# A change to a kernel

A Trainium2 kernel in raw Bass. Each change is traced through the code before it is run; then its result is given, and at the end why.

## The inputs

From the reference program:

~~~python
D_MODEL = 1024
BATCH = 1
SEQ = 256
DEPTH = 2
CHUNK = 64
Q_BLOCK = 128
MLA_HEADS = 8
MLA_NOPE = 64
MLA_ROPE = 32
MLA_V = 64
MLA_Q_RANK = 256
MLA_KV_RANK = 128
ROPE_THETA = 10000.0
CONV_GROUPS = 4
CONV_GROUP_WIDTH = 64
CONV_CH = CONV_GROUPS * CONV_GROUP_WIDTH
CONV_WIDTH = 3
SB_HEADS = 4
SB_HEAD_DIM = 64
SB_WIDTH = SB_HEADS * SB_HEAD_DIM
D_MIX = MLA_HEADS * MLA_V + CONV_CH + SB_WIDTH
IN_SIZES = (MLA_Q_RANK, MLA_KV_RANK, MLA_ROPE,
            CONV_CH, CONV_CH, CONV_CH,
            SB_WIDTH, SB_WIDTH, SB_WIDTH)
IN_COLS = sum(IN_SIZES)
IN_SPLITS = tuple(int(v) for v in np.cumsum(IN_SIZES)[:-1])
PEER_HEADS = 8
PEER_N_KEYS = 128
PEER_N_EXPERTS = PEER_N_KEYS * PEER_N_KEYS
PEER_D_KEY = 256
PEER_HALF = PEER_D_KEY // 2
PEER_TOPK = 16
PEER_TOKEN_BLOCK = 128
LN_EPS = 1e-5
RMS_EPS = 1e-6
DEEPNORM_ALPHA = (2.0 * DEPTH) ** 0.25
DEEPNORM_BETA = (8.0 * DEPTH) ** -0.25
NEG_INF = -1e30
GRID_W = 64
CTX_LEN = 256
HEAD_DIM = 64
N_Q_HEADS = 8
def setup_inputs(seed=0):
    out = dict(first_inputs(seed))
    for name, value in second_inputs(seed + 1).items():
        if name != "x":
            out[name + "_2"] = value
    return out
def setup_inputs(seed=0):
    import zlib
    import numpy as np
    out = dict(_drawn_inputs(seed))
    spreads = {}
    factors = {'q_norm_g': 8.0,
     'kv_norm_g': 8.0,
     'norm_pre_mix_2': 2.801,
     'norm_post_mix_2': 2.749,
     'norm_post_ffn_2': 2.94,
     'sink_2': 64.0}
    for name, (base, spread) in spreads.items():
        noise = np.random.default_rng([zlib.crc32(name.encode()), seed]).standard_normal(out[name].shape)
        drawn = base * np.exp(spread * noise) if base else spread * noise
        out[name] = __import__('jax').numpy.asarray(drawn.astype(out[name].dtype))
    for name, factor in factors.items():
        out[name] = (out[name] * factor).astype(out[name].dtype)
    return out
~~~

## The kernel

This version passes the check below. Parts that the changes do not touch are left out, as marked.

~~~python
import itertools
import math
from contextlib import ExitStack
import numpy as np
import concourse.bass as bass
from concourse import mybir
P = 128
D = 1024
DC = D // P
S = 256
NT = S // P
LAYERS = 2
ALPHA = (2.0 * LAYERS) ** 0.25
LN_EPS, RMS_EPS = 1e-5, 1e-6
H1, NOPE, ROPE, VD = 8, 64, 32, 64
QK = NOPE + ROPE
QR, KVR = 256, 128
RH = ROPE // 2
CW = 256
SBH, SBD = 4, 64
IN1 = QR + KVR + ROPE + 3 * CW + 3 * SBH * SBD
LAT = QR + KVR + ROPE
KEYS, TOPK, PH = 128, 16, 8
SETS = 2 * PH
PICKS = PH * TOPK
EXPERTS = KEYS * KEYS
H2, HD, KVH = 8, 64, 2
AW = H2 * HD
FW = 512
FF = 2816
NF = FF // P
MODC = 32
CONST = {}
# ... lines 34 to 39 left out
NCONST = _at
def constants():
    c = np.zeros((P, NCONST), np.float32)
    def put(name, a):
        lo, hi = CONST[name]
        c[:, lo:hi] = np.asarray(a, np.float32).reshape(P, hi - lo)
# ... lines 46 to 70 left out
    put("invf", np.tile(np.float32(10000.0) ** (-np.arange(RH, dtype=np.float32) / RH), (P, 1)))
    put("iota", np.tile(np.arange(TOPK), (P, 1)))
# ... lines 73 to 76 left out
def network(nc, d, out):
    f32, u32, i32, bf16 = mybir.dt.float32, mybir.dt.uint32, mybir.dt.int32, mybir.dt.bfloat16
    ALU, ACT, AX = mybir.AluOpType, mybir.ActivationFunctionType, mybir.AxisListType
    ctx = ExitStack()
    with ctx:
        ctx.enter_context(nc.allow_non_contiguous_dma(reason="small vectors and column blocks of weights"))
        def sb(name, shape, dt=f32):
            return ctx.enter_context(nc.sbuf_tensor(name, shape, dt))
        def sem(name):
            return ctx.enter_context(nc.semaphore(name))
        NW, WC = 3, 2048
        WIDE = 36
        NS = 9
        NR = NS - 3
        K_ = sb("consts", [P, NCONST])
        X = sb("X", [P, NT, D])
        XC = sb("XC", [P, NT, D])
        XN = sb("XN", [P, NT, D])
        HT = sb("HT", [P, DC, S])
        HN = sb("HN", [P, D])
        W = sb("W", [P, NW, WC])
        RING = sb("RING", [P, NR, D])
        ACC = sb("ACC", [P, D])
        JUNK = ACC[:, :].bitcast(bf16).rearrange("p (e n) -> p e n", e=2)
        GA = sb("GA", [P, 5, D])
        ROWT = sb("ROWT", [P, 2, 512])
        ROWS = sb("ROWS", [P, 2, D])
        COLV = sb("COLV", [P, 5, P])
        CACT = sb("CACT", [P, DC, 32])
        CR = sb("CR", [P, 3, MODC])
        MC = sb("MC", [P, 4, MODC])
# ... lines 108 to 111 left out
        COS = sb("COS", [P, NT, RH])
        SIN = sb("SIN", [P, NT, RH])
        ST6 = sb("ST6", [P, NT, 2, 6])
        ST4 = sb("ST4", [P, NT, 4, 6])
        MV = sb("MV", [P, NT, 2])
        MV2 = sb("MV2", [P, NT, 2, 2])
        VE = sb("VE", [P, NT, 2])
        SD = sb("SD", [P, NT, 2])
        RSD = sb("RSD", [P, NT, 2])
# ... lines 121 to 123 left out
        SINK = sb("SINK", [P, 2, 8])
        SE = sb("SE", [P, NT, 8])
        EX = sb("EX", [P, NT, PICKS], u32)
        GW = sb("GW", [P, NT, PICKS])
        PS8 = sb("PS8", [P, PH])
        ACTS = sb("ACTS", [P, PICKS])
        POS = sb("POS", [P, NT], i32)
        WK = sb("WORK", [P, 16384])
        def const(name):
            lo, hi = CONST[name]
            return K_[:, lo:hi]
        ident = const("ident")
        def carve(at, n):
            return WK[:, at:at + n]
        ANG = carve(13312, 4 * NT * RH).rearrange("p (v t n) -> p v t n", v=4, t=NT)
        CIN = carve(0, 5 * P).rearrange("p (s c) -> p s c", s=5)
# ... lines 140 to 145 left out
        QL = carve(4096, NT * LAT).rearrange("p (t n) -> p t n", t=NT)
        KT1 = carve(6144, 2048).rearrange("p (h s) -> p h s", h=H1)
        PT1 = carve(8192, 3072)
        ZS, SP = carve(8192, 1536), carve(9728, 1536)
        ES = carve(11264, 1536)
        CB = carve(12800, 512).rearrange("p (j s) -> p j s", j=2)
        CC = carve(6912, 512).rearrange("p (j s) -> p j s", j=2)
        UU = carve(7424, 2 * (S + 2)).rearrange("p (j s) -> p j s", j=2)
        SQT = carve(14208, 512).rearrange("p (j s) -> p j s", j=2)
        SKZ = carve(14720, 1024).rearrange("p (h s) -> p h s", h=SBH)
        SV = carve(15744, 512).rearrange("p (t n) -> p t n", t=NT)
        RT = carve(13568, 640)
        LNQ = carve(6144, NT * (QR + KVR)).rearrange("p (t n) -> p t n", t=NT)
        LTT = carve(12800, 3 * S).rearrange("p (c s) -> p c s", c=3)
        GROUPS = 4
        GHEADS, GSETS, GP = PH // GROUPS, SETS // GROUPS, PICKS // GROUPS
        PQ = carve(0, 4096).rearrange("p (u s) -> p u s", u=SETS)
        SS = {(l, t): carve(at, 2048).rearrange("p (u n) -> p u n", u=SETS)
              for l, t, at in ((0, 0, 4096), (0, 1, 0), (1, 0, 8320), (1, 1, 8320))}
        TM = carve(10368, GHEADS * 256)
        CD = carve(10880, GHEADS * 256)
        EQ = carve(11392, GP * TOPK)
        SKN = carve(12288, 2048).rearrange("p (h e n) -> p h e n", h=PH, e=2)
        SKT = XN[:, :, :].rearrange("p t n -> p (t n)").rearrange("p (u n) -> p u n", u=SETS)
        TV = carve(12416, GSETS * TOPK).rearrange("p (u k) -> p u k", u=GSETS)
        TI = carve(12480, GSETS * TOPK).bitcast(u32).rearrange("p (u k) -> p u k", u=GSETS)
        TIF = carve(12544, GSETS * TOPK).rearrange("p (u k) -> p u k", u=GSETS)
        BV = carve(12608, GP).rearrange("p (h k) -> p h k", h=GHEADS)
        BP = carve(12640, GP).bitcast(u32).rearrange("p (h k) -> p h k", h=GHEADS)
        BQ = carve(12672, 2 * GP).bitcast(u32).rearrange("p (e k) -> p e k", e=2)
        BF = carve(12736, 2 * GP).rearrange("p (e k) -> p e k", e=2)
        EF = carve(12800, 2 * GP).rearrange("p (e k) -> p e k", e=2)
        V1B = carve(0, 1024).rearrange("p (t h n) -> p t h n", t=NT, h=H1)
        KT1B = carve(1024, 2048).rearrange("p (h s) -> p h s", h=H1)
        SKZB = carve(3072, 1024).rearrange("p (h s) -> p h s", h=SBH)
        SVB = carve(4096, 512).rearrange("p (t n) -> p t n", t=NT)
        UUB = carve(4608, 2 * (S + 2)).rearrange("p (j s) -> p j s", j=2)
        CBB = carve(5124, 256).rearrange("p (j s) -> p j s", j=2)
        CCB = carve(5380, 256).rearrange("p (j s) -> p j s", j=2)
        SQTB = carve(5636, 256).rearrange("p (j s) -> p j s", j=2)
        ZSB = carve(5892, 1024)
        QLB = carve(6916, LAT)
        LNQB = carve(7332, QR + KVR)
        LTTB = carve(7716, 3 * P).rearrange("p (c s) -> p c s", c=3)
        QT1B = carve(6916, 1024).rearrange("p (h s) -> p h s", h=H1)
        PQB = carve(5124, 2048).rearrange("p (u s) -> p u s", u=SETS)
        DIAG = carve(5124, 3072).rearrange("p (k n) -> p k n", k=24)
# ... lines 193 to 195 left out
        SKNB = carve(10368, 2048).rearrange("p (h e n) -> p h e n", h=PH, e=2)
        SLOT = [RING[:, s, :] for s in range(NR)] + [carve(16384 - (NS - s) * D, D) for s in range(NR, NS)]
        QKV = carve(0, 1536).rearrange("p (t n) -> p t n", t=NT)
        KZN = carve(1536, 1024).rearrange("p (t v n) -> p t v n", t=NT, v=4)
        QT2 = carve(2560, 1024).rearrange("p (c s) -> p c s", c=4)
        KTL = carve(3584, 1024).rearrange("p (v s) -> p v s", v=4)
        UF = carve(4608, 1024).rearrange("p (t n) -> p t n", t=NT)
        PF = carve(5632, 2048).rearrange("p (c n) -> p c n", c=4)
        MW = carve(7680, 1024).rearrange("p (c e n) -> p c e n", c=4, e=2)
# ... lines 205 to 214 left out
        SL = (S2_["l"], RING[:, 0:4, :].rearrange("p s n -> p (s n)").rearrange("p (h n) -> p h n", h=H2))
        DG = RING[:, 4, :].rearrange("p (e h n) -> p e h n", e=2, h=4)
        GU = carve(0, NF * S).rearrange("p (f s) -> p f s", f=NF)
        RB = 5
        BK = [ctx.enter_context(nc.psum_tensor(f"bank{i}", [P, 512], f32)) for i in range(RB)]
        OB = ctx.enter_context(nc.psum_tensor("obank", [P, 512], f32))
        HB = ctx.enter_context(nc.psum_tensor("hrows", [P, D], f32))
# ... lines 222 to 225 left out
        v_step, a_step = sem("v_step"), sem("a_step")
# ... lines 227 to 234 left out
        def gather(l, t, table, k):
            return ((l * NT + t) * 2 + table) * PICKS + k
        SHARED = [(0, 1), (1, 0)]
        BY_PE = {(0, 1): [78 + 3 * i for i in range(16)], (1, 0): [54 + 3 * i for i in range(24)]}
# ... lines 239 to 243 left out
        def given_back(g):
            who_, n_ = freed_by[g]
            return (slots_free, n_) if who_ == "V" else (slots_passed, n_)
        def vector_done(g):
            return sum(1 for w_, _ in freed_by[:g] if w_ == "V")
        def place(n):
            return n % (2 * NW) if n < WIDE else n % NW
        def landed(n):
            if n < WIDE:
                return w_landed[place(n)], 16 * (n // (2 * NW) + 1)
            return w_landed[place(n)], 16 * (WIDE // (2 * NW) + (n - WIDE) // NW + 1)
        def held_before(n):
            return n - 2 * NW if n < WIDE + NW else n - NW
        def mark(kind, p):
            if (kind, p) not in marks:
                marks[kind, p] = sem(f"{kind}_{p}")
            return marks[kind, p]
        banks, order = {}, []
        by_count = {"V": 0, "A": 0}
        def wait_full(eng, name):
            n = banks[name][0]
            eng.wait_ge(filled, n + 1)
            return BK[n % RB]
        def wait_empty(eng, *names):
            for name in names:
                _, by, count = banks[name]
                eng.wait_ge(emptied[by], count)
# ... lines 271 to 275 left out
        GATES = {("b0", 0): (0, 1), ("b1", 0): (3, 1), ("c0", 1): (0, 2), ("c0", 2): (3, 4), ("l1", 1): (3, 4)}
        FIRST, SECOND, GATE1, GATE2 = (0, 1, 2, 3), (4, 5, 6, 7), (8, 9), (10, 11)
        def group_column(q):
            return (q // 4) * 3 * D + (q % 4) * 512 if q < 8 else (2 * D, 5 * D)[(q - 8) // 2] + (q % 2) * 512
        def columns_order(groups):
            groups = list(groups)
            events = [("mr", groups[0])]
            for before, q in zip(groups, groups[1:]):
                events += [("mr", q), ("mc", before)]
            return events + [("mc", groups[-1])]
        block = ctx.enter_context(nc.Block())
        @block.tensor
        def _(pe):
            passed = [0]
            chunks = []
            def open_bank(name, by):
                n = len(order)
                if n >= RB:
                    wait_empty(pe, order[n - RB])
                by_count[by] += 1
                banks[name] = (n, by, by_count[by])
                order.append(name)
                return BK[n % RB]
            def weight(src):
                n = len(chunks)
                k, cols = src.shape[1], src.shape[2]
                at = place(n)
                room = W[:, at, :] if at < NW else RING[:, 2 * (at - NW):2 * (at - NW) + 2, :].rearrange("p s n -> p (s n)")
                view = room[:, 0:k * cols].rearrange("p (k c) -> p k c", k=k)
                e = {"src": src, "dst": view, "n": n, "free": None}
                chunks.append(e)
                stream.append(e)
                pe.wait_ge(*landed(n))
                return view
            def last_read(mm, closing):
                if closing:
                    mm.then_inc(filled, 1)
                    chunks[-1]["free"] = (filled, closing)
                else:
                    passed[0] += 1
                    mm.then_inc(w_passed, 1)
                    chunks[-1]["free"] = (w_passed, passed[0])
            def load(pairs, landed, after=None):
                stream.append({"pairs": pairs, "landed": landed, "after": after})
            nrows = [0]
            def load_rows(a, b):
                load([(ROWS[:, 0, :], a.partition_broadcast(P)), (ROWS[:, 1, :], b.partition_broadcast(P))],
                     rows_landed, (rows_read, nrows[0]) if nrows[0] else None)
                nrows[0] += 1
            def transposes(name, by, parts, rows=P):
                b = open_bank(name, by)
                for j, a in enumerate(parts):
                    mm = pe.transpose(b[0:rows, j * P:(j + 1) * P], a, ident)
                mm.then_inc(filled, 1)
            def cols_of(w_, c0, n, k=DC):
                return w_.rearrange("(k p) n -> p k n", p=P)[:, :, c0:c0 + n]
            def by_tokens(name, by, w, cols, hT, closing=True):
                b = open_bank(name, by)
                K = w.shape[1]
                for t in range(NT):
                    for k in range(K):
                        mm = pe.matmul(b[:, t * 256:t * 256 + cols], hT[:, k, t * P:(t + 1) * P], w[:, k, 0:cols],
                                       start=(k == 0), stop=(k == K - 1))
                last_read(mm, banks[name][0] + 1)
            def by_columns(name, by, w, hT):
                b = open_bank(name, by)
                for j in range(2):
                    for k in range(DC):
                        mm = pe.matmul(b[:, j * S:(j + 1) * S], w[:, k, j * P:(j + 1) * P], hT[:, k, :],
                                       start=(k == 0), stop=(k == DC - 1))
                last_read(mm, banks[name][0] + 1)
            def pace(g):
                if g is not None:
                    pe.wait_ge(slots_free, vector_done(g))
# ... lines 350 to 378 left out
            def modulated(p, i, ny, by="VA"):
                pe.wait_ge(mark("y", p), ny)
                for c2 in range(4):
                    transposes(("hT", p, i, c2), by[c2 % 2],
                               [XN[:, t, (2 * c2 + j) * P:(2 * c2 + j + 1) * P] for j in range(2) for t in range(NT)])
            def wait_hT(p, i):
                wait_empty(pe, *[("hT", p, i, c2) for c2 in range(4)])
# ... lines 386 to 390 left out
                def wch(c0, n):
                    return weight(win[:, :, c0:c0 + n])
# ... lines 393 to 509 left out
                def scores(t, i):
                    wait_empty(pe, ("pq", p, 2 * i), ("pq", p, 2 * i + 1), ("kk", p, i))
                    b = open_bank(("ps", p, t, i), "A")
                    for j in range(4):
                        mm = pe.matmul(b[:, j * P:(j + 1) * P], PQ[:, 4 * i + j, t * P:(t + 1) * P],
                                       SKT[:, 4 * i + j, :], start=True, stop=True)
                    mm.then_inc(filled, 1)
# ... lines 517 to 522 left out
            def by_halves(name, by, src, t, tokens, columns):
                b = open_bank(name, by)
                T = slice(t * P, (t + 1) * P)
# ... lines 526 to 539 left out
            def tile1(l, t):
                p, q = f"b{l}", (f"b{l}", t)
                aw = d["ada_w"][l]
                T = slice(t * P, (t + 1) * P)
                def lifted(i):
                    pe.wait_ge(mark("y", p), 2 * t + i + 1)
                    for hf in range(2):
                        transposes(("hT", q, i, hf), "A", [XN[:, t, (4 * hf + j) * P:(4 * hf + j + 1) * P] for j in range(4)])
                    wait_empty(pe, ("hT", q, i, 0), ("hT", q, i, 1))
# ... lines 549 to 641 left out
                def scores(i):
                    wait_empty(pe, ("pq", q, i), ("kk", q, i))
                    b = open_bank(("ps", p, t, i), "A")
                    for j in range(4):
                        mm = pe.matmul(b[:, j * P:(j + 1) * P], PQB[:, 4 * i + j, :], SKT[:, 4 * i + j, :],
                                       start=True, stop=True)
                    mm.then_inc(filled, 1)
# ... lines 649 to 668 left out
            def block2(p, l, who, kv_only=False):
                S2, PT2, WB = S2_[who], PT2_[who], WB_[who]
                V, VA = ("V", "VA") if who == "l" else ("A", "AA")
# ... lines 672 to 713 left out
                def fourier():
                    wait_empty(pe, *[("pf", p, c) for c in range(4)], ("mw", p, 0), ("mw", p, 1))
                    for i in range(2):
                        b = open_bank(("fo", p, i), "A")
                        for j in range(2):
                            c = 2 * i + j
                            pe.matmul(b[:, j * S:(j + 1) * S], MW[:, c, 0, :], PF[:, c, 0:S], start=True, stop=False)
                            mm = pe.matmul(b[:, j * S:(j + 1) * S], MW[:, c, 1, :], PF[:, c, S:2 * S],
                                           start=False, stop=True)
                        mm.then_inc(filled, 1)
# ... lines 724 to 738 left out
                        def values(c):
                            wait_empty(pe, ("pT", p, t, 2 * c), ("pT", p, t, 2 * c + 1))
                            g = slice((c // 2) * HD, (c // 2 + 1) * HD)
                            for k in range(4):
                                vals = QKV[:, k, 640:768][:, g] if k < 2 else (VC0, VC1)[l][:, k % 2, g]
                                for e in range(2):
                                    mm_ = pe.matmul(OB[rows[e], c * P:(c + 1) * P], vals, PT2[:, (2 * c + e) % 4, k, :],
                                                    start=(k == 0), stop=(k == 3))
                            return mm_
# ... lines 748 to 768 left out
                        def values(h):
                            wait_empty(pe, ("pT", p, t, h))
                            g = slice((h // 4) * HD, (h // 4 + 1) * HD)
                            for k in range(2):
                                mm_ = pe.matmul(OB[:, h * HD:(h + 1) * HD], PT2[:, h % 4, k, :], (VC0, VC1)[l][:, k, g],
                                                start=(k == 0), stop=(k == 1))
                            return mm_
# ... lines 776 to 916 left out
        MODS = {"b0": 0, "b1": 0, "c0": 1, "c1": 1, "l0": 2, "l1": 3}
        def stepper(eng, chain):
            n, last = {}, [None]
            def do(ins, s=chain):
                n[s.name] = n.get(s.name, 0) + 1
                ins.then_inc(s, 1)
                last[0] = (s, n[s.name])
            def settle():
                eng.wait_ge(*last[0])
            return do, settle, n
        def two(ap):
            return ap.rearrange("p (t n) -> p t n", t=2)
        @block.scalar
        def _(act):
            do, settle, n = stepper(act, a_step)
            A = act.activation
            def free(name, ins):
                do(ins, emptied["A"])
                assert n[emptied["A"].name] == banks[name][2] and banks[name][1] == "A", name
            def copy(name, out_, src=None, scale=1.0):
                b = wait_full(act, name)
                free(name, A(out_, b[:, :] if src is None else src(b), ACT.Copy, scale=scale))
            def root(p, i, both=False):
                act.wait_ge(mark("var", p), i)
                do(A(SD[:, :, :] if both else SD[:, :, 0], VE[:, :, :] if both else VE[:, :, 0], ACT.Sqrt), mark("std", p))
            def root_of_squares(p, i):
                for t in range(NT):
                    act.wait_ge(mark("xu", p), NT * (i - 1) + t + 1)
                    do(A(XN[:, t, :], X[:, t, :], ACT.Square, accum_out=VE[:, t, 1:2]))
                settle()
                do(A(SD[:, :, 0], VE[:, :, 1], ACT.Sqrt, bias=const("eps"), scale=1.0 / D), mark("std", p if i == 1 else "l1"))
            def root1(p, t, i, both=False):
                act.wait_ge(mark("var", p), i)
                c = slice(0, 2 if both else 1)
                do(A(SD[:, t, c], VE[:, t, c], ACT.Sqrt), mark("std", p))
            def modulate(p, i, chunks=(1, 3)):
                m, sh = MODS[p], (0 if i == 0 else 16)
                for c2 in chunks:
                    b = wait_full(act, ("hT", p, i, c2))
                    for j in range(2):
                        c = 2 * c2 + j
                        ins = A(HT[:, c, :], b[:, j * S:(j + 1) * S], ACT.Identity,
                                bias=MC[:, m, sh + c:sh + c + 1], scale=MC[:, m, sh + 8 + c:sh + 9 + c])
                        free(("hT", p, i, c2), ins) if j else do(ins)
# ... lines 961 to 974 left out
            def all_of(steps):
                for _ in steps:
                    pass
# ... lines 978 to 1048 left out
            def tile1(l, t):
                p, q = f"b{l}", (f"b{l}", t)
                T = slice(t * P, (t + 1) * P)
                m, steps = MODS[p], 4 * t
                def lifted(i):
                    sh = 16 * i
                    for hf in range(2):
                        b = wait_full(act, ("hT", q, i, hf))
                        for j in range(4):
                            c = 4 * hf + j
                            ins = A(HT[:, c, T], b[:, j * P:(j + 1) * P], ACT.Identity,
                                    bias=MC[:, m, sh + c:sh + c + 1], scale=MC[:, m, sh + 8 + c:sh + 9 + c])
                            free(("hT", q, i, hf), ins) if j == 3 else do(ins)
# ... lines 1062 to 1126 left out
                def scores(i):
                    copy(("ps", p, t, i), SS[l, t][:, 4 * i:4 * i + 4, :], lambda b: b[:, :].rearrange("p (u n) -> p u n", u=4))
# ... lines 1129 to 1139 left out
            def weigh(l, t):
                p = f"b{l}"
                act.wait_ge(mark("tx", p), t + 1)
                do(A(GW[:, t, :], GW[:, t, :], ACT.Exp), mark("te", p))
            def gelu(l, t):
                p = f"b{l}"
                act.wait_ge(mark("dots", p), t + 1)
                do(A(ACTS[:, :], ACTS[:, :], ACT.Gelu), mark("gelu", p))
            def block2(p, l, who, kv_only=False):
# ... lines 1149 to 1166 left out
                KT = KTL if who == "l" else (KC0, KC1)[l]
# ... lines 1168 to 1179 left out
                def exponentials(t, S2, half):
                    hs = slice(half * (H2 // 2), (half + 1) * (H2 // 2))
                    act.wait_ge(mark("smax", p), 2 * t + half + 1)
                    do(A(SE[:, t, hs], SE[:, t, hs], ACT.Exp), mark("se", p))
                    for h in range(hs.start, hs.stop):
                        do(A(S2[:, h, :], S2[:, h, :], ACT.Exp, bias=MX8[:, t, h:h + 1], accum_out=SUM8[:, t, h:h + 1]),
                           mark("ex", p))
                def context_scores(t, heads):
                    for h in heads:
                        b = wait_full(act, ("s", p, t, h))
                        do(A(SL[t][:, h, S:2 * S], b[:, S:2 * S], ACT.Copy, scale=HD ** -0.5), mark("sx", p))
                def fourier():
                    for i in range(2):
                        copy(("fo", p, i), HT[:, 4 + 2 * i:6 + 2 * i, :], lambda b: two(b[:, :]))
                def probabilities(t, heads):
                    for h in heads:
                        copy(("pT", p, t, h), PT2[:, h % 4, :, :],
                             lambda b: b[:, 0:nb * P].rearrange("p (b n) -> p b n", b=nb))
# ... lines 1198 to 1289 left out
        def _(ve):
            do, settle, n = stepper(ve, v_step)
            def free(name, ins):
                do(ins, emptied["V"])
                assert n[emptied["V"].name] == banks[name][2] and banks[name][1] == "V", name
            def copy(name, out_, src=None):
                b = wait_full(ve, name)
                free(name, ve.tensor_copy(out_, b[:, :] if src is None else src(b)))
            nrows = [0]
            def rows_here():
                nrows[0] += 1
                ve.wait_ge(rows_landed, 32 * nrows[0])
            def mean_squares(p, parts):
                settle()
                for t in range(NT):
                    do(ve.bn_aggr(MV[:, t, :], parts[:, t, :, :]))
                settle()
                do(ve.tensor_tensor(VE[:, :, 0], MV[:, :, 0], MV[:, :, 0], ALU.mult))
                settle()
                do(ve.scalar_tensor_tensor(out=VE[:, :, 0], in0=VE[:, :, 0], scalar=RMS_EPS, in1=MV[:, :, 1],
                                           op0=ALU.add, op1=ALU.add), mark("var", p))
# ... lines 1311 to 1327 left out
            def normalise(p, i, src, eps, rms, dst, done):
                stats(p, i, src, eps, rms)
                for t in range(NT):
                    if rms:
                        ins = ve.tensor_scalar(dst[:, t, :], src[:, t, :], RSD[:, t, 0:1], None, ALU.mult)
                    else:
                        ins = ve.tensor_scalar(dst[:, t, :], src[:, t, :], MV[:, t, 0:1], RSD[:, t, 0:1],
                                               ALU.subtract, ALU.mult)
                    do(ins, done) if t and done else do(ins)
                settle()
            def modulate(p, i):
                m, sh = MODS[p], (0 if i == 0 else 16)
                for c2 in (0, 2):
                    b = wait_full(ve, ("hT", p, i, c2))
                    for j in range(2):
                        c = 2 * c2 + j
                        ins = ve.tensor_scalar(HT[:, c, :], b[:, j * S:(j + 1) * S], MC[:, m, sh + 8 + c:sh + 9 + c],
                                               MC[:, m, sh + c:sh + c + 1], ALU.mult, ALU.add)
                        free(("hT", p, i, c2), ins) if j else do(ins)
            def finish_mod(p, src_pass, col, half, norm, who):
                m, r, h = MODS[p], (0, 24)[half], half * 16
                wait_empty(ve, *[("mc", src_pass, q) for q in range(4 * half, 4 * half + 4)])
                do(ve.tensor_tensor(MC[:, m, h:h + 8], CR[:, who, h:h + 8], COLV[:, col, r:r + 8], ALU.add))
                c = slice(h + 8, h + 16)
                do(ve.scalar_tensor_tensor(out=MC[:, m, c], in0=CR[:, who, c], scalar=1.0, in1=COLV[:, col, r + 8:r + 16],
                                           op0=ALU.add, op1=ALU.add), v_step if norm else mark("mod", p))
                settle()
                if norm:
                    do(ve.tensor_tensor(MC[:, m, c], MC[:, m, c], COLV[:, col, 48 + 8 * half:56 + 8 * half], ALU.mult),
                       mark("mod", p))
                    settle()
            def over_tiles(row, width=D):
                return row.rearrange("p (o n) -> p o n", o=1).to_broadcast([P, NT, width])
            def rotate(x1, x2, cos, sin, ta, tb, done=None):
                do(ve.tensor_tensor(ta, x1, sin, ALU.mult))
                do(ve.tensor_tensor(tb, x2, sin, ALU.mult))
                settle()
                do(ve.tensor_tensor(x1, x1, cos, ALU.mult))
                do(ve.tensor_tensor(x2, x2, cos, ALU.mult))
                settle()
                do(ve.tensor_tensor(x1, x1, tb, ALU.subtract))
                do(ve.tensor_tensor(x2, x2, ta, ALU.add))
                settle()
# ... lines 1371 to 1453 left out
            def softmax_weights(p, t):
                w = GW[:, t, :].rearrange("p (h k) -> p h k", h=PH)
                ve.wait_ge(mark("te", p), t + 1)
                do(ve.tensor_reduce(PS8[:, :], w, AX.X, ALU.add))
                settle()
                do(ve.reciprocal(PS8[:, :], PS8[:, :]))
                settle()
                do(ve.tensor_tensor(w, w, PS8[:, :].unsqueeze(2).to_broadcast([P, PH, TOPK]), ALU.mult))
                settle()
            PER = 4
            ROUNDS = PICKS // PER
            def dots(p, l, t, rounds):
                k0, nr = rounds
                for k in range(PER * k0, PER * (k0 + nr)):
                    g = gather(l, t, 0, k)
                    ve.wait_ge(rows_in[g % NS], 16 * (g // NS + 1))
                    if g >= 2:
                        ve.wait_ge(slots_free, vector_done(g) - 1)
                    ve.scalar_tensor_tensor(out=JUNK[:, g % 2, :], in0=SLOT[g % NS], scalar=1.0, in1=HB[:, :],
                                            op0=ALU.mult, op1=ALU.mult, accum_out=ACTS[:, k:k + 1])\
                      .then_inc(slots_free, 1)
            def sums(l, t, rounds):
                k0, nr = rounds
                for k in range(PER * k0, PER * (k0 + nr)):
# ... lines 1478 to 1489 left out
                    ins.then_inc(slots_free, 1)
            def stage(l, t, table, plan):
                p = f"b{l}"
                if table == 0 and (l or t):
                    do(ve.tensor_copy(HB[:, :], HN[:, :]))
                    settle()
                for k in range(ROUNDS):
                    sums(l, t, (k, 1)) if table else dots(p, l, t, (k, 1))
                    for step in plan.get(k, ()):
                        next(step, None)
                ve.wait_ge(slots_free, vector_done(gather(l, t, table + 1, 0)))
                if table == 0:
                    do(ve.tensor_copy(ACTS[:, 0:1], ACTS[:, 0:1]), mark("dots", p))
                    softmax_weights(p, t)
                    ve.wait_ge(mark("gelu", p), t + 1)
                    do(ve.tensor_tensor(ACTS[:, :], ACTS[:, :], GW[:, t, :], ALU.mult), mark("weighed", p))
                    settle()
                    return
                if (l, t) in SHARED:
                    q = ("b1", SHARED.index((l, t)))
                    for hf in range(2):
                        b = wait_full(ve, ("sum", q, hf))
                        c = slice(hf * 512, (hf + 1) * 512)
                        free(("sum", q, hf), ve.tensor_tensor(ACC[:, c], ACC[:, c], b[:, :], ALU.add))
                    settle()
                do(ve.tensor_tensor(HB[:, :], HB[:, :], ACC[:, :], ALU.add))
                settle()
                do(ve.tensor_tensor(HB[:, :], HB[:, :], GA[:, GATES[p, 0][1], :], ALU.mult))
                settle()
                do(ve.scalar_tensor_tensor(out=X[:, t, :], in0=X[:, t, :], scalar=ALPHA, in1=HB[:, :],
                                           op0=ALU.mult, op1=ALU.add))
                settle()
                moments(p, t)
            std_seen = {"b0": 4, "b1": 0}
            def moments(p, t):
                for hf in range(2):
                    do(ve.bn_stats(ST4[:, t, hf, :], X[:, t, hf * 512:(hf + 1) * 512]))
                settle()
                do(ve.bn_aggr(MV[:, t, :], ST4[:, t, 0:2, :]))
                settle()
                do(ve.tensor_scalar(VE[:, t, 0:1], MV[:, t, 1:2], LN_EPS, None, ALU.add), mark("var", p))
            def inverse(p, t, both=False):
                std_seen[p] += 1
                ve.wait_ge(mark("std", p), std_seen[p])
                c = slice(0, 2 if both else 1)
                do(ve.reciprocal(RSD[:, t, c], SD[:, t, c]))
                settle()
            def scaled_rows(p, t):
                inverse(p, t)
                rows_here()
                do(ve.scalar_tensor_tensor(out=X[:, t, :], in0=X[:, t, :], scalar=MV[:, t, 0:1], in1=ROWS[:, 0, :],
                                           op0=ALU.subtract, op1=ALU.mult))
                settle()
                do(ve.scalar_tensor_tensor(out=X[:, t, :], in0=X[:, t, :], scalar=RSD[:, t, 0:1], in1=ROWS[:, 1, :],
                                           op0=ALU.mult, op1=ALU.add), rows_read)
                settle()
            def standard(p, t):
                inverse(p, t)
                do(ve.tensor_scalar(XN[:, t, :], X[:, t, :], MV[:, t, 0:1], RSD[:, t, 0:1], ALU.subtract, ALU.mult),
                   mark("y", p))
            def tile1(l, t):
                p, q = f"b{l}", (f"b{l}", t)
                gs = GATES[p, 0]
                T = slice(t * P, (t + 1) * P)
# ... lines 1554 to 1675 left out
            def block1(l):
# ... lines 1677 to 1684 left out
                def finish_gate(half, bias, s):
                    wait_empty(ve, *[("ga", p, 0, half, hf) for hf in range(2)])
                    g = GA[:, gs[half], :]
                    do(ve.scalar_tensor_tensor(out=g, in0=g, scalar=1.0, in1=bias, op0=ALU.add, op1=ALU.add), s)
# ... lines 1689 to 1699 left out
                def tap(w, j):
                    c = 51 + 2 * w + j
                    return COLV[:, l, c:c + 1]
# ... lines 1703 to 1828 left out
                def gate():
                    finish_gate(1, GA[:, 4, :], mark("gated", p))
                    yield
                every = {k: [choices] * (1 + k % 2) for k in range(ROUNDS)}
                every[15] = [choices] * 2 + [gate()]
                stage(l, 0, 0, every)
                for _ in choices:
                    pass
            def layer_norm(p, i, parts=None):
                stats(p, i, X, LN_EPS, False, parts)
                rows_here()
                for t in range(NT):
                    do(ve.scalar_tensor_tensor(out=X[:, t, :], in0=X[:, t, :], scalar=MV[:, t, 0:1], in1=ROWS[:, 0, :],
                                               op0=ALU.subtract, op1=ALU.mult))
                settle()
                for t in range(NT):
                    do(ve.scalar_tensor_tensor(out=X[:, t, :], in0=X[:, t, :], scalar=RSD[:, t, 0:1], in1=ROWS[:, 1, :],
                                               op0=ALU.mult, op1=ALU.add), rows_read if t == NT - 1 else v_step)
                settle()
            def gate_rows(p, whos):
                gates = [GATES[p, u] for u in whos]
                wait_empty(ve, *[("ga", p, u, half, hf) for u in whos for half in range(2) for hf in range(2)])
                for op in (ALU.add, ALU.mult):
                    rows_here()
                    for i, gs in enumerate(gates):
                        for half in range(2):
                            do(ve.tensor_tensor(GA[:, gs[half], :], GA[:, gs[half], :], ROWS[:, half, :], op),
                               rows_read if i == len(gates) - 1 and half else v_step)
                    settle()
                    yield
            def gate_row(p, u, half):
                wait_empty(ve, *[("ga", p, u, half, hf) for hf in range(2)])
                rows_here()
                g = GA[:, GATES[p, u][half], :]
                do(ve.tensor_tensor(g, g, ROWS[:, 0, :], ALU.add))
                settle()
                do(ve.tensor_tensor(g, g, ROWS[:, 1, :], ALU.mult), rows_read)
                settle()
            def inverse_root(p, i):
                ve.wait_ge(mark("std", p), i)
                do(ve.reciprocal(RSD[:, :, 0], SD[:, :, 0]))
                settle()
            def rows_over_root(p, i):
                inverse_root(p, i)
                for t in range(NT):
                    ins = ve.tensor_scalar(XN[:, t, :], X[:, t, :], RSD[:, t, 0:1], None, ALU.mult)
                    do(ins, mark("y", p)) if t else do(ins)
                settle()
            def block2(p, l, who, kv_only=False):
                S2, PT2, SG, WB = S2_[who], PT2_[who], SG_[who], WB_[who]
                nb = 4 if who == "l" else 2
                xs = X if who == "l" else XC
                if who == "c":
                    for half in range(1 if kv_only else 2):
                        for q, u in (("c", 2), ("l", 1)):
                            finish_mod(f"{q}{l}", p, 2 + l, half, True, u)
                    if not kv_only:
                        yield from gate_rows(p, (1, 2))
                gs = GATES[("c0", 2) if p == "c0" else ("c0", 1) if p == "l0" else ("l1", 1)]
                do(ve.memset(KZN, 0.0))
                if not kv_only:
                    do(ve.memset(WB, 0.0), mark("zero", p))
                if p == "c0":
                    ve.wait_ge(ctx_loaded, 16)
                if p == "l1":
                    rows_over_root("l1", 1)
                else:
                    normalise(p, 1, xs, RMS_EPS, True, XN, mark("y", p))
                yield
                if who == "l":
                    modulate(p, 0)
                    yield
                wait_empty(ve, ("kv", p))
                if who == "l":
                    x = QKV[:, :, 0:640].rearrange("p t (h i e) -> p t h i e", h=10, e=2)
                    full = [P, NT, 10, 32]
                    cs = [const(c).rearrange("p (t n) -> p t n", t=NT).unsqueeze(2).to_broadcast(full) for c in ("cos2", "sin2")]
                    rotate(x[:, :, :, :, 0], x[:, :, :, :, 1], cs[0], cs[1],
                           R2[:, 0:640].rearrange("p (t h n) -> p t h n", t=NT, h=10),
                           R2[:, 640:1280].rearrange("p (t h n) -> p t h n", t=NT, h=10))
                else:
                    do(ve.tensor_copy((VC0, VC1)[l][:, :, :], QKV[:, :, 640:768]))
                for g in range(KVH):
                    for e in range(2):
                        do(ve.tensor_copy(KZN[:, :, 2 * g + e, e * HD:(e + 1) * HD],
                                          QKV[:, :, AW + g * HD:AW + (g + 1) * HD]),
                           mark("kz", p) if g and e else v_step)
                settle()
                yield
                if kv_only:
                    return
                if who == "l":
                    copy(("kT", p, 0), KTL[:, 0:2, :], lambda b: two(b[:, :]))
                    copy(("qT", p, 0), QT2[:, 0:2, :], lambda b: two(b[:, :]))
                    for i in range(2):
                        copy(("mw", p, i), MW[:, 2 * i:2 * i + 2, :, :], lambda b: b[:, :].rearrange("p (c e n) -> p c e n", c=2, e=2))
                win = const("window").rearrange("p (t n) -> p t n", t=NT)
                def maxima(t, S2, hs):
                    do(ve.tensor_reduce(MX8[:, t, hs], S2[:, hs, :], AX.X, ALU.max))
                    settle()
                    do(ve.tensor_tensor(MX8[:, t, hs], MX8[:, t, hs], SINK[:, l, hs], ALU.max))
                    settle()
                    do(ve.tensor_scalar(MX8[:, t, hs], MX8[:, t, hs], -1.0, None, ALU.mult))
                    settle()
                    do(ve.tensor_tensor(SE[:, t, hs], SINK[:, l, hs], MX8[:, t, hs], ALU.add), mark("smax", p))
                def inverse_sums(t, hs):
                    do(ve.tensor_tensor(RS8[:, t, hs], SUM8[:, t, hs], SE[:, t, hs], ALU.add))
                    settle()
                    do(ve.reciprocal(RS8[:, t, hs], RS8[:, t, hs]))
                    settle()
                half_heads = [slice(h0, h0 + H2 // 2) for h0 in (0, H2 // 2)]
                if who == "c":
                    for t in range(NT):
                        wait_empty(ve, *[("s", p, t, h) for h in range(H2)])
                        for hs in half_heads:
                            maxima(t, S2, hs)
                        yield
                        ve.wait_ge(mark("se", p), 2 * t + 2)
                        ve.wait_ge(mark("ex", p), (t + 1) * H2)
                        inverse_sums(t, slice(0, H2))
                        ve.wait_ge(mark("o", p), t + 1)
                        do(ve.tensor_tensor(XN[:, t, 0:512].rearrange("p (h n) -> p h n", h=H2),
                                            OB[:, :].rearrange("p (h n) -> p h n", h=H2),
                                            RS8[:, t, :].unsqueeze(2).to_broadcast([P, H2, HD]), ALU.mult), mark("oe", p))
                        yield
                else:
                    def scores(t, half):
                        hs = half_heads[half]
                        for h in range(hs.start, hs.stop):
                            b = wait_full(ve, ("s", p, t, h))
                            ve.wait_ge(mark("sx", p), t * H2 + h + 1)
                            free(("s", p, t, h), ve.scalar_tensor_tensor(out=SL[t][:, h, 0:S], in0=b[:, 0:S], scalar=HD ** -0.5,
                                                                         in1=win[:, t, :], op0=ALU.mult, op1=ALU.add))
                        settle()
                        maxima(t, SL[t], hs)
                    def diagonals(t, half):
                        hs = half_heads[half]
                        if t:
                            wait_full(ve, ("pT", p, 0, 4 * half + 3))
                        ve.wait_ge(mark("ex", p), t * H2 + 4 * half + 4)
                        inverse_sums(t, hs)
                        do(ve.tensor_tensor(DG[:, half, :, :], ident.unsqueeze(1).to_broadcast([P, 4, P]),
                                            RS8[:, t, hs].unsqueeze(2).to_broadcast([P, 4, P]), ALU.mult), mark("dg", p))
                    def probabilities(t, heads):
                        for h in heads:
                            copy(("pT", p, t, h), PT2[:, h % 4, :, :],
                                 lambda b: b[:, 0:nb * P].rearrange("p (b n) -> p b n", b=nb))
                    def values(t):
                        ve.wait_ge(mark("o", p), t + 1)
                        do(ve.tensor_copy(HT[:, 0:4, t * P:(t + 1) * P], OB[:, :].rearrange("p (c n) -> p c n", c=4)), mark("oe", p))
                    scores(0, 0)
                    scores(0, 1)
                    scores(1, 0)
                    diagonals(0, 0)
                    diagonals(0, 1)
                    scores(1, 1)
                    for half in range(2):
                        probabilities(0, (4 * half, 4 * half + 2))
                        diagonals(1, half)
                    values(0)
                    probabilities(1, range(0, H2, 2))
                    values(1)
                if who == "l":
                    for j in range(4):
                        b = wait_full(ve, ("mx", p, j))
                        for t in range(NT):
                            do(ve.bn_stats(ST4[:, t, j, :], b[:, t * 256:(t + 1) * 256]))
                        free(("mx", p, j), ve.tensor_tensor(XN[:, :, j * 256:(j + 1) * 256], two(b[:, :]),
                                                            over_tiles(GA[:, gs[0], j * 256:(j + 1) * 256], 256), ALU.mult))
                else:
                    wait_empty(ve, *[("mx", p, j) for j in range(4)])
                def residual(i, g):
                    settle()
                    stats(p, i, XN, RMS_EPS, True)
                    for t in range(NT):
                        do(ve.scalar_tensor_tensor(out=XN[:, t, :], in0=XN[:, t, :], scalar=RSD[:, t, 0:1], in1=GA[:, g, :],
                                                   op0=ALU.mult, op1=ALU.mult))
                    settle()
                    do(ve.tensor_tensor(xs[:, :, :], xs[:, :, :], XN[:, :, :], ALU.add), mark("xu", p))
                    settle()
                def gated_residual(i, parts, names=()):
                    mean_squares(p, parts)
                    for k, name in enumerate(names):
                        c = slice((k % 2) * 512, (k % 2 + 1) * 512)
                        free(name, ve.tensor_tensor(XN[:, k // 2, c], wait_full(ve, name)[:, :], GA[:, gs[1], c], ALU.mult))
                    settle()
                    inverse_root(p, i)
                    for t in range(NT):
                        do(ve.scalar_tensor_tensor(out=X[:, t, :], in0=XN[:, t, :], scalar=RSD[:, t, 0:1], in1=X[:, t, :],
                                                   op0=ALU.mult, op1=ALU.add), mark("xu", p))
                if who == "c":
                    residual(2, gs[0])
                    yield
                    wait_empty(ve, *[("ps", "b1", 1, i) for i in range(4)])
                    normalise(p, 3, xs, RMS_EPS, True, XN, mark("y", p))
                else:
                    gated_residual(2, ST4)
                    rows_over_root(p, 3)
                yield
                if who == "l":
                    modulate(p, 2)
                if p == "l0":
                    finish_mod("l1", "l1", 3, 1, True, 0)
                if who == "l":
                    gate_row("l1", 1, l)
                for f in range(NF):
                    b = wait_full(ve, ("gu", p, f))
                    ve.wait_ge(mark("sg", p), f + 1)
                    free(("gu", p, f), ve.tensor_tensor(GU[:, f, :], SG[:, f % 2, :], b[:, S:2 * S], ALU.mult))
                    if f % 2:
                        yield
                names = [("dn", p, t, hf) for t in range(NT) for hf in range(2)]
                if who == "l":
                    for k, name in enumerate(names):
                        do(ve.bn_stats(ST6[:, k // 2, k % 2, :], wait_full(ve, name)[:, :]))
                    gated_residual(4, ST6, names)
                else:
                    wait_empty(ve, *names)
                    residual(4, gs[1])
                yield
            do(ve.memset(CACT[:, :, :], 0.0))
            do(ve.memset(CIN, 0.0), mark("cleared", "all"))
            def closing(l, t):
                scaled_rows(f"b{l}", t)
                yield
            def finish(*steps):
                for s in steps:
                    for _ in s:
                        pass
            c0, c1 = block2("c0", 0, "c"), block2("c1", 1, "c", kv_only=True)
            block1(0)
            stage(0, 0, 1, {k: [c0] for k in (0, 3, 5, 10, 16, 20, 22, 26, 30)})
            for t in range(NT):
                a = tile1(1, t)
                stage(t, 1 - t, 0, {k: [a] for k in ((0, 1, 4, 12, 13, 15, 17, 18, 20, 24, 29),
                                                     (0, 1, 4, 11, 12, 14, 16, 17, 19, 23, 28))[t]})
                stage(t, 1 - t, 1, {**{k: [a] for k in (0, 1)}, **{8 + (23 * i) // 20: [a] for i in range(5 * GROUPS)}})
                finish(a)
            a = closing(1, 0)
            stage(1, 1, 0, {0: [a], 1: [c0], **{9 + (14 * i) // 5: [c0] for i in range(9)}})
            stage(1, 1, 1, {2: [c0], 5: [c0], 21: [c0], 23: [c1], 28: [c1]})
            finish(c0, c1, closing(1, 1))
            for p, l in (("l0", 0), ("l1", 1)):
                for _ in block2(p, l, "l"):
                    pass
INPUTS = ["x", "c", "positions", "ada_w", "ada_b", "w_in", "q_norm_g", "kv_norm_g", "w_uq", "w_ukv", "conv_w", "w_o",
          "ln1_g", "ln1_b", "peer_wq", "peer_k1", "peer_k2", "peer_u", "peer_v", "ln2_g", "ln2_b", "c_2", "ctx_2",
          "c_ctx_2", "w_ada_2", "b_ada_2", "norm_pre_mix_2", "norm_post_mix_2", "norm_pre_ffn_2", "norm_post_ffn_2",
          "w_in_2", "w_out_2", "w_fourier_2", "sink_2", "w_gate_2", "w_up_2", "w_down_2"]
def kernel(**inputs):
    import concourse.bacc as bacc
    from concourse.bass_utils import run_bass_kernel_spmd
    nc = bacc.Bacc("TRN2", target_bir_lowering=False, num_devices=1)
    arrays, d = {}, {}
    for name in INPUTS:
        arrays[f"in_{name}"] = np.ascontiguousarray(inputs[name])
    arrays["in_consts"] = constants()
    for key, a in arrays.items():
        d[key[3:]] = nc.dram_tensor(key, a.shape, mybir.dt.from_np(a.dtype), kind="ExternalInput").ap()
    out = nc.dram_tensor("out_x", (1, S, D), mybir.dt.float32, kind="ExternalOutput").ap()
    network(nc, d, out)
    got = run_bass_kernel_spmd(nc, [arrays], core_ids=[0])
    return got.results[0]["out_x"]
~~~

## The check

Each version is built for the chip and then run in the instruction-level simulator with its race detector on. The run must end, and the outputs must be finite and agree with the reference within bounds. A version can fail by a data race, a semaphore race, a deadlock, NaN or inf, wrong values, a read of memory that it has not written, or a refusal by the build. The simulator fills memory that was never written with NaN and refuses most reads of bytes that still belong to an earlier tile. The race detector takes semaphore waits and drains, with what follows from them, as order. Queue order serves between TensorE's matmuls and transposes, except in the row-tile case below; on another engine it does not order a compute instruction's write after an earlier compute instruction's read, whatever the distance. It also counts as data races, when nothing orders them, two engines on one PSUM bank and 32-partition quadrant, reads included; two matmuls from different row tiles of one tiling mode into one bank and quadrant; and two Pool instructions in which different Q7 cores both read or both write the same 16 partitions, the cores being counted from each operand's start partition. A wait on an engine's compute instruction covers its earlier compute instructions. Most reads of SBUF or PSUM bytes last written under another tensor's name are refused, padding included.

## Change 1, to the kernel above

~~~diff
--- before.py
+++ after.py
@@ -2057,11 +2057,11 @@
                         pass
             c0, c1 = block2("c0", 0, "c"), block2("c1", 1, "c", kv_only=True)
             block1(0)
-            stage(0, 0, 1, {k: [c0] for k in (0, 3, 5, 10, 16, 20, 22, 26, 30)})
+            stage(0, 0, 1, {k: [c0] for k in (0, 3, 5, 10, 16, 20, 22, 26)})
             for t in range(NT):
                 a = tile1(1, t)
-                stage(t, 1 - t, 0, {k: [a] for k in ((0, 1, 4, 12, 13, 15, 17, 18, 20, 24, 29),
-                                                     (0, 1, 4, 11, 12, 14, 16, 17, 19, 23, 28))[t]})
+                before = [[c0], []][t]
+                stage(t, 1 - t, 0, {k: (before if k == 0 else []) + [a] for k in (0, 1, 4, 11, 12, 14, 16, 17, 19, 23, 28)})
                 stage(t, 1 - t, 1, {**{k: [a] for k in (0, 1)}, **{8 + (23 * i) // 20: [a] for i in range(5 * GROUPS)}})
                 finish(a)
             a = closing(1, 0)
~~~

### Trace

1. Hunk 1 drops trip 30 from the `c0` plan of `stage(0, 0, 1)`, leaving eight trips. It adds `before = [[c0], []][t]`, so for t=0 `stage(0, 1, 0)` runs `c0` once at round 0, ahead of `a`. It also replaces the t=0 list (0,1,4,12,13,15,17,18,20,24,29) by (0,1,4,11,12,14,16,17,19,23,28); the t=1 list is unchanged. Only Vector program order alters. Buffers in play include X, XN, XC, ST4, MV, VE, SD, RSD; marks are `var`, `std`, `xu`.

2. Which part of `c0` moves? Counting yields in `block2("c0", 0, "c")`: `gate_rows` gives 1 and 2, `normalise` 3, the `kz` part 4, and the t=0 and t=1 loop gives 5, 6, 7, 8. The ninth `next` starts at `wait_empty(ve, *[("mx", p, j) ...])`, runs `residual(2, gs[0])` and stops at the yield after it. Trips 0,3,5,10,16,20,22,26 consume eight, and the ninth is now round 0 of `stage(0, 1, 0)`. The total is still nine, so later `c0` trips resume where they did.

3. Is the generator order in round 0 right for XN? The plan is `[c0, a]`, and `residual` ends with `settle()` after XN is added into `xs`. A later XN write by `tile1(1, 0)` is on the same engine after that settle. XN itself is closed by that line.

4. What now sits between the old and the new place of the ninth step? Rounds 30 and 31 of `sums`, then the tail of `stage(0, 0, 1)`. That tail updates X[:, 0, :] and calls `moments("b0", 0)`, which writes ST4[:, 0, 0:2], then `MV[:, 0, :]`, then `VE[:, 0, 0:1]` with `mark("var", p)`. Next `stage(0, 1, 0)` copies HN to HB, runs round 0 of `dots`, and the moved `residual` comes.

5. Who consumes the moments? `scaled_rows(f"b{l}", t)` calls `inverse`, with `std_seen["b0"]` going from 4 to 5, reads `SD[:, 0, 0:1]`, and then reads `MV[:, 0, 0:1]` and `RSD[:, 0, 0:1]`. The printed `closing` shows that use for b1. For b0 tile 0 the natural place is `tile1(1, 0)`, whose Vector lines are partly left out. Either way it can only follow the moments, and no `tile1(1, 0)` step ran before round 0.

6. Does the moved step touch the same bytes? `residual` calls `stats(p, 2, XN, RMS_EPS, True)`. `stats` is left out, but `mean_squares` is printed: for both t it does `ve.bn_aggr(MV[:, t, :], parts[:, t, :, :])`, then writes `VE[:, :, 0]` and marks `var` of c0. ScalarE's `root` turns `VE[:, :, 0]` into `SD[:, :, 0]`, and RSD is read afterwards by `residual`. Tile 0 columns of VE, SD and RSD are shared with b0, and MV too on that path.

7. Is that ordered against ScalarE? ScalarE's `root1("b0", 0, i)` waits only on `mark("var", "b0")`, which `moments` has already raised, then reads `VE[:, 0, c]` and writes `SD[:, 0, c]`. Its exact place in the ScalarE queue is left out, so both places are followed.

8. If `root1` precedes `root("c0", 2)`: ScalarE reads VE[:, 0, 0] once var b0 is up, while Vector, with no wait on std b0, writes `VE[:, :, 0]` for c0. The waits met on the way (`mx`, `rows_in`, `slots_free`) do not show that read finished, unless mx evacuations follow it in the queue, which would contradict the old order, where c0's std came before var b0.

9. If `root("c0", 2)` precedes `root1`, as the old Vector order suggests: Vector waits for std c0, then its reciprocal reads `SD[:, :, 0]`. ScalarE goes on to `root1`, whose var b0 is already satisfied, and writes `SD[:, 0, 0]` with nothing waiting for that reciprocal. Before the change var b0 was raised after the reciprocal, which ordered the pair. The Trainium skill's architecture page says engines run in parallel and synchronise only through semaphores, so this is an unordered read and write.

10. Values as well: on the printed `mean_squares`, MV[:, 0, 0] holds the c0 mean when `scaled_rows` subtracts it, and in the order of step 9 `root1` takes its root from c0's VE. X tile 0 would then be normalised wrongly.

11. A hang? `residual` needs mx and std c0, both fed by engines whose c0 work precedes tile1's, and the counts of std and var are unchanged. No cycle shows. The t=0 shift by one round rests on `tile1` lines left out; no finding there.

12. Weighed: the statistics buffers are reused between `moments` and their consumer. The race on SD (or VE) is met during the run, before any output comparison; wrong values stand behind it. The forecast is a data race.

Verdict before the run: it fails with a data race (chance of passing: 5 in 100).

### Result

The version failed with a data race.

~~~text
RaceCondition: Single-core race (core 0)
WRITE(SD) without proper synchronization with prior op READ(SD) which is DVE instruction #842, but this WRITE is only synchronized with DVE instructions through #841.
Prior Instruction I-13501 : DVE Reciprocal wait:S[std_c0]>=2 out=[dt.float32@RSD_set:[[4, 128], [2, 2]]] in=[dt.float32@SD_set:[[4, 128], [2, 2]]]  update:S[v_step]++1
Current Instruction I-10883 : ACT Activation wait:S[var_b0]>=5 out=[dt.float32@SD_set:[[4, 128], [1, 1]]] in=[dt.float32@VE_set:[[4, 128], [1, 1]], 0, 1, 0] func=ActivationFunctionType.Sqrt  update:S[std_b0]++1
~~~

## Trying a fix

Step 9 found it: the I-13501 `Reciprocal` on DVE, #842, waits `std_c0` >= 2 and reads both `SD` columns; the ACT write I-10883 waits only `var_b0` >= 5, which `moments` raised earlier, so it covers #841 only. The repair must place the tile 0 `moments` after the moved `c0` step and before `a`.

~~~diff
--- before.py
+++ after.py
@@ -1520,5 +1520,6 @@
                                            op0=ALU.mult, op1=ALU.add))
                 settle()
-                moments(p, t)
+                if (l, t) != (0, 0):
+                    moments(p, t)
             std_seen = {"b0": 4, "b1": 0}
             def moments(p, t):
@@ -2056,4 +2057,7 @@
                     for _ in s:
                         pass
+            def first_moments():
+                moments("b0", 0)
+                yield
             c0, c1 = block2("c0", 0, "c"), block2("c1", 1, "c", kv_only=True)
             block1(0)
@@ -2061,5 +2065,5 @@
             for t in range(NT):
                 a = tile1(1, t)
-                before = [[c0], []][t]
+                before = [[c0, first_moments()], []][t]
                 stage(t, 1 - t, 0, {k: (before if k == 0 else []) + [a] for k in (0, 1, 4, 11, 12, 14, 16, 17, 19, 23, 28)})
                 stage(t, 1 - t, 1, {**{k: [a] for k in (0, 1)}, **{8 + (23 * i) // 20: [a] for i in range(5 * GROUPS)}})
~~~

Round 0 of `stage(0, 1, 0)` becomes `c0`, `moments`, `a`, so `var_b0` reaches 5 only after the reciprocal and every other read of `residual`, and `MV` and `VE` then hold the b0 values. X tile 0 is final and settled before. Counts stay the same, and the ScalarE order agrees with the old one. The remaining risk is a left-out ordering that leaned on rounds 30 and 31, or on the t=0 list that now runs a step one round earlier. Chance of passing: 83 in 100.

The patched version passed the check.

The run bears out the order `c0`, `moments`, `a`; on a chip it was not run. The patch cures the fault and keeps all of change 1; it moves only tile 0's `moments`, behind the copy to `HB`, round 0 of `dots` and `residual`. No run tested the changed t=0 list alone. That list runs eight of its eleven steps one round earlier, not one step, and of rounds 30 and 31 the moved step newly crosses only round 31. The cause misreads two points: the reciprocal reads column 0 of both tiles, not "both `SD` columns", and #841 likely comes from ScalarE's earlier `var_c0` wait, since `var_b0` was raised before that.

## Why change 1 failed

The rule comes from the check: a wait on an engine's compute instruction covers that instruction and its earlier compute instructions, none after it. In the kernel above the ninth `next` of `c0` ended before the closing `moments(p, t)`, so the mark that releases `root1` also covered the reciprocal. After the change that mark is raised first, and nothing makes ScalarE's write of `SD` wait for the reciprocal. The Trainium skill's architecture page says engines synchronise only through semaphores, so a chip has the hazard too.

The trace in hindsight. The forecast was right, and step 9 decided it. The result settles the doubt of step 7: the pair is the order of step 9, not that of step 8. Step 4 miscounts: in `stage` a plan's steps run after their round's `sums`, so trip 30 already followed round 30, and only the `sums` of round 31 and the tail lie between the old place and the end of the stage. The forecast does not rest on it.

Step 5 rested on left-out `tile1` lines, step 7 on left-out lines of the ScalarE queue, and step 6 partly on left-out `stats`. Step 10's wrong values were not seen, since the run stopped on the race; the patched version lacks that fault too, because `moments` writes `MV` and `VE` of tile 0 after `residual` has used them. For step 11, the failing run stopped on the race and shows nothing about a hang; the patched version ended with the same order of `c0` and `a`, which agrees with the step.

To carry over. When a generator step is moved across a stage boundary, list the scratch statistics it shares with that stage's tail (here `SD`, `VE`, `MV`), and check that some wait still orders each conflicting access on another engine against the step's own. Here the wait on `var_b0` gave that order only while the mark was raised after the step's last read of `SD`.
